# A change to a kernel

A Trainium2 kernel in Tile. Each change is traced through the code before it is run; then its result is given, and at the end why.

## The reference

~~~python
import jax, jax.numpy as jnp
from jax import lax
import numpy as np
D_MODEL = 1024
BATCH = 1
SEQ = 512
DEPTH = 2
CHUNK = 64
N_MIXERS = 2
N_LAYERS_A = (DEPTH + N_MIXERS - 1) // N_MIXERS
N_LAYERS_B = DEPTH // N_MIXERS
CONV_A_WIDTH = 31
CONV_B_WIDTH = 3
N_GROUPS = 4
EXPERTS_PER_GROUP = 8
N_EXPERTS = N_GROUPS * EXPERTS_PER_GROUP
TOP_K = 2
D_EXPERT = D_MODEL // 2
ROUTE_BLOCK = 128
ALPHA = (2.0 * DEPTH) ** 0.25
BETA = (8.0 * DEPTH) ** -0.25
LN_EPS = 1e-5
kernel_name = "hybrid_conv_hmoe_deepnorm_adaln"
def layer_norm(x, g, b):
    xf = x.astype(jnp.float32)
    mu = jnp.mean(xf, axis=-1, keepdims=True)
    var = jnp.mean(jnp.square(xf - mu), axis=-1, keepdims=True)
    y = (xf - mu) * lax.rsqrt(var + LN_EPS)
    return (y * g.astype(jnp.float32) + b.astype(jnp.float32)).astype(x.dtype)
def causal_depthwise_conv(u, w):
    k = w.shape[0]
    return lax.conv_general_dilated(
        u, w[:, None, :].astype(u.dtype), window_strides=(1,), padding=[(k - 1, 0)],
        dimension_numbers=("NWC", "WIO", "NWC"), feature_group_count=u.shape[-1])
def conformer_conv(h, w_in, b_in, w_dw, b_dw, ln_g, ln_b, w_out, b_out):
    a, g = jnp.split(h @ w_in + b_in, 2, axis=-1)
    u = a * jax.nn.sigmoid(g)
    u = causal_depthwise_conv(u, w_dw) + b_dw
    u = jax.nn.silu(layer_norm(u, ln_g, ln_b))
    return u @ w_out + b_out
def short_gated_conv(h, w_in, w_dw, w_out):
    gb, gc, v = jnp.split(h @ w_in, 3, axis=-1)
    u = causal_depthwise_conv(gc * v, w_dw)
    return (gb * u) @ w_out
def hierarchical_moe(h, w_group, b_group, w_router, b_router, w_gate, w_up, w_down):
    bsz, seq, d = h.shape
    t = bsz * seq
    xf = h.reshape(t, d)
    g_logits = (xf @ w_group + b_group).astype(jnp.float32)
    g_probs = jax.nn.softmax(g_logits, axis=-1)
    g_idx = jnp.argmax(g_logits, axis=-1).astype(jnp.int32)
    g_w = jnp.take_along_axis(g_probs, g_idx[:, None], axis=-1)
    e_logits = (xf @ w_router + b_router).astype(jnp.float32).reshape(t, N_GROUPS, EXPERTS_PER_GROUP)
    e_logits = jnp.take_along_axis(e_logits, g_idx[:, None, None], axis=1)[:, 0]
    e_probs = jax.nn.softmax(e_logits, axis=-1)
    top_p, top_e = lax.top_k(e_probs, TOP_K)
    top_p = top_p / jnp.sum(top_p, axis=-1, keepdims=True)
    weights = (g_w * top_p).reshape(-1)
    flat_e = (g_idx[:, None] * EXPERTS_PER_GROUP + top_e.astype(jnp.int32)).reshape(-1)
    n_assign = t * TOP_K
    order = jnp.argsort(flat_e)
    sorted_e = flat_e[order]
    sorted_tok = (order // TOP_K).astype(jnp.int32)
    counts = jnp.zeros((N_EXPERTS,), jnp.int32).at[flat_e].add(1)
    starts = jnp.cumsum(counts) - counts
    padded = (counts + ROUTE_BLOCK - 1) // ROUTE_BLOCK * ROUTE_BLOCK
    pad_ends = jnp.cumsum(padded)
    pad_starts = pad_ends - padded
    dest = pad_starts[sorted_e] + (jnp.arange(n_assign, dtype=jnp.int32) - starts[sorted_e])
    n_slots = n_assign + N_EXPERTS * ROUTE_BLOCK
    n_blocks = n_slots // ROUTE_BLOCK
    slot_tok = jnp.full((n_slots,), t, jnp.int32).at[dest].set(sorted_tok)
    block_start = jnp.arange(n_blocks, dtype=jnp.int32) * ROUTE_BLOCK
    block_e = jnp.minimum(jnp.sum(pad_ends[None, :] <= block_start[:, None], axis=-1), N_EXPERTS - 1)
    x_pad = jnp.concatenate([xf, jnp.zeros((1, d), xf.dtype)], axis=0)
    xb = x_pad[slot_tok].reshape(n_blocks, ROUTE_BLOCK, d)
    def expert_block(args):
        xblk, e = args
        hid = jax.nn.silu(xblk @ w_gate[e]) * (xblk @ w_up[e])
        return hid @ w_down[e]
    yb = lax.map(expert_block, (xb, block_e)).reshape(n_slots, d)
    contrib = weights[order][:, None].astype(xf.dtype) * yb[dest]
    y = jnp.zeros((t, d), xf.dtype).at[sorted_tok].add(contrib)
    return y.reshape(bsz, seq, d)
def setup_inputs(seed: int = 0) -> dict:
    key = jax.random.key(seed)
    ks = jax.random.split(key, 26)
    D, F = D_MODEL, D_EXPERT
    nrm = lambda k, shape, s: jax.random.normal(k, shape, jnp.float32) * s
    return {
        "x": nrm(ks[0], (BATCH, SEQ, D), 1.0),
        "c": nrm(ks[1], (BATCH, D), 1.0),
        "ada_w": nrm(ks[2], (DEPTH, D, 6 * D), 0.5 * D ** -0.5),
        "ada_b": nrm(ks[3], (DEPTH, 6 * D), 0.01),
        "a_w_in": nrm(ks[4], (N_LAYERS_A, D, 2 * D), D ** -0.5),
        "a_b_in": nrm(ks[5], (N_LAYERS_A, 2 * D), 0.01),
        "a_w_dw": nrm(ks[6], (N_LAYERS_A, CONV_A_WIDTH, D), CONV_A_WIDTH ** -0.5),
        "a_b_dw": nrm(ks[7], (N_LAYERS_A, D), 0.01),
        "a_ln_g": 1.0 + nrm(ks[8], (N_LAYERS_A, D), 0.01),
        "a_ln_b": nrm(ks[9], (N_LAYERS_A, D), 0.01),
        "a_w_out": nrm(ks[10], (N_LAYERS_A, D, D), BETA * D ** -0.5),
        "a_b_out": nrm(ks[11], (N_LAYERS_A, D), 0.01),
        "b_w_in": nrm(ks[12], (N_LAYERS_B, D, 3 * D), D ** -0.5),
        "b_w_dw": nrm(ks[13], (N_LAYERS_B, CONV_B_WIDTH, D), CONV_B_WIDTH ** -0.5),
        "b_w_out": nrm(ks[14], (N_LAYERS_B, D, D), BETA * D ** -0.5),
        "mix_ln_g": 1.0 + nrm(ks[15], (DEPTH, D), 0.01),
        "mix_ln_b": nrm(ks[16], (DEPTH, D), 0.01),
        "ffn_ln_g": 1.0 + nrm(ks[17], (DEPTH, D), 0.01),
        "ffn_ln_b": nrm(ks[18], (DEPTH, D), 0.01),
        "r_w_group": nrm(ks[19], (DEPTH, D, N_GROUPS), D ** -0.5),
        "r_b_group": nrm(ks[20], (DEPTH, N_GROUPS), 0.01),
        "r_w_expert": nrm(ks[21], (DEPTH, D, N_EXPERTS), D ** -0.5),
        "r_b_expert": nrm(ks[22], (DEPTH, N_EXPERTS), 0.01),
        "e_w_gate": nrm(ks[23], (DEPTH, N_EXPERTS, D, F), D ** -0.5),
        "e_w_up": nrm(ks[24], (DEPTH, N_EXPERTS, D, F), D ** -0.5),
        "e_w_down": nrm(ks[25], (DEPTH, N_EXPERTS, F, D), BETA * F ** -0.5),
    }
def reference(x, c, ada_w, ada_b, a_w_in, a_b_in, a_w_dw, a_b_dw, a_ln_g, a_ln_b, a_w_out, a_b_out,
              b_w_in, b_w_dw, b_w_out, mix_ln_g, mix_ln_b, ffn_ln_g, ffn_ln_b,
              r_w_group, r_b_group, r_w_expert, r_b_expert, e_w_gate, e_w_up, e_w_down):
    c_act = jax.nn.silu(c)
    for i in range(DEPTH):
        mods = (c_act @ ada_w[i] + ada_b[i])[:, None, :]
        sh_m, sc_m, g_m, sh_f, sc_f, g_f = jnp.split(mods, 6, axis=-1)
        h = x * (1.0 + sc_m) + sh_m
        j = i // N_MIXERS
        if i % N_MIXERS == 0:
            y = conformer_conv(h, a_w_in[j], a_b_in[j], a_w_dw[j], a_b_dw[j],
                               a_ln_g[j], a_ln_b[j], a_w_out[j], a_b_out[j])
        else:
            y = short_gated_conv(h, b_w_in[j], b_w_dw[j], b_w_out[j])
        x = layer_norm(ALPHA * x + (1.0 + g_m) * y, mix_ln_g[i], mix_ln_b[i])
        h = x * (1.0 + sc_f) + sh_f
        y = hierarchical_moe(h, r_w_group[i], r_b_group[i], r_w_expert[i], r_b_expert[i],
                             e_w_gate[i], e_w_up[i], e_w_down[i])
        x = layer_norm(ALPHA * x + (1.0 + g_f) * y, ffn_ln_g[i], ffn_ln_b[i])
    return x
_drawn_inputs = setup_inputs
def setup_inputs(seed=0):
    import zlib
    import numpy as np
    out = dict(_drawn_inputs(seed))
    spreads = {}
    factors = {'a_b_in': 7.358,
     'a_b_dw': 4.652,
     'a_ln_g': 5.368,
     'a_ln_b': 7.573,
     'a_b_out': 3.825,
     'mix_ln_b': 2.744,
     'ffn_ln_g': 2.949,
     'ffn_ln_b': 8.099,
     'r_b_group': 4.645,
     'r_b_expert': 6.759}
    for name, (base, spread) in spreads.items():
        noise = np.random.default_rng([zlib.crc32(name.encode()), seed]).standard_normal(out[name].shape)
        drawn = base * np.exp(spread * noise) if base else spread * noise
        out[name] = __import__('jax').numpy.asarray(drawn.astype(out[name].dtype))
    for name, factor in factors.items():
        out[name] = (out[name] * factor).astype(out[name].dtype)
    return out
~~~

## The kernel

This version passes the check below. Parts that the changes do not touch are left out, as marked.

~~~python
from collections import deque
from contextlib import ExitStack
import concourse.bass as bass
import concourse.tile as tile
from concourse import mybir
from concourse._compat import with_exitstack
F32 = mybir.dt.float32
F32R = mybir.dt.float32r
BF = mybir.dt.bfloat16
I32 = mybir.dt.int32
AF = mybir.ActivationFunctionType
OP = mybir.AluOpType
AX = mybir.AxisListType
ET = mybir.EngineType
D = 1024
SEQ = 512
KD = 8
NQ = 4
DEPTH = 2
NE = 32
NG = 4
CAP = 64
TAPS = 31
ALPHA = (2.0 * DEPTH) ** 0.25
EPS = 1e-5
RING = 6
NW2 = 21
LAST = 3
BIG = 1e30
FAR = 4096.0
PASSES = ((2, 2), (1, 1, 1, 1), (4,), (2, 2), (3, 1), (2, 2), (4,), (2, 2), (2, 2), (3, 1), (4,), (2, 2), (2, 2),
          (2, 2), (4,), (1, 1, 1, 1))
NP = len(PASSES)
SLOTS = [n for p in PASSES for n in p]
FIRST = [sum(len(p) for p in PASSES[:g]) for g in range(NP)]
RANKS = [-2, -1] + [0] * (NE - 2)
for _r, _p in enumerate(sorted(range(2, NE), key=lambda p: (-SLOTS[p], p))):
    RANKS[_p] = _r
STEPS = (0, 2, 2, 2, 2, 1, 1, 0)
TAPS_PE = (0, 0, 0, 0, 0, 0, 0, 10)
TAPS_G = (12, 12, 12, 12, 12, 11, 11, 6)
@with_exitstack
def trunk_kernel(ctx: ExitStack, tc: tile.TileContext, x, c, ada_w, ada_b, a_w_in, a_b_in, a_w_dw, a_b_dw,
# ... lines 44 to 47 left out
    sb = ctx.enter_context(tc.tile_pool(name="sb", bufs=1))
    pp = ctx.enter_context(tc.tile_pool(name="pp", bufs=1, space=bass.MemoryType.PSUM))
    ctx.enter_context(tc.manual_schedule())
    V, S, G, PE = nc.vector, nc.scalar, nc.gpsimd, nc.tensor
    def T(shape, dt, tag, bufs=1):
        return sb.tile(shape, dt, name=tag, tag=tag, bufs=bufs)
    def W(shape, dt=F32):
        return sb.tile(shape, dt, name="w2", tag="w2", bufs=NW2)
    def M(shape, dt=F32):
        return sb.tile(shape, dt, name="w4", tag="w4", bufs=4)
    PB = {"a": 4, "b": 2, "c": 2}
    def P(tag, shape=(128, 512)):
        return pp.tile(list(shape), F32, name="p" + tag, tag=tag, bufs=PB[tag])
    def bc(ap, shape):
        return ap.to_broadcast(shape)
    todo, have = deque(), deque()
    state = {"out": 0}
    ids = {}
    def pump(n=RING):
        while todo and state["out"] < n:
            have.append(todo.popleft()())
            state["out"] += 1
    def unit():
        return have.popleft()
    def done(n=1):
        state["out"] -= n
        pump()
    def R(shape):
        return sb.tile(shape, F32, name="ring", tag="ring", bufs=RING)
    def u_ada(i, r, kp):
        def f():
            t = R([128, 2, 2048])
            nc.sync.dma_start(t, ada_w[i, kp * 256:(kp + 1) * 256, r * 2048:(r + 1) * 2048]
                              .rearrange("(k p) n -> p k n", p=128))
            return t
        return f
    def u_ada1(i, v, kq):
        def f():
            t = R([128, 4, D])
            w = ada_w[i, kq * 512:(kq + 1) * 512, v * D:(v + 1) * D].rearrange("(k p) n -> p k n", p=128)
            for z in (slice(0, 3), slice(3, 4)) if kq else (slice(0, 4),):
                nc.sync.dma_start(t[:, z], w[:, z])
            return t
        return f
    def u_ain(q):
        def f():
            t = R([128, KD, 2, 256])
            for h in (1, 0):
                nc.sync.dma_start(t[:, :, h, :], a_w_in[0, :, h * D + q * 256:h * D + q * 256 + 256]
                                  .rearrange("(k p) n -> p k n", p=128))
            return t
        return f
    def u_bin(nb):
        def f():
            t = R([128, 3, KD, 128])
            for z, part in enumerate((1, 2, 0)):
                nc.sync.dma_start(t[:, z], b_w_in[0, :, part * D + nb * 128:part * D + nb * 128 + 128]
                                  .rearrange("(k p) n -> p k n", p=128))
            return t
        return f
    def u_out(w, h):
        def f():
            t = R([128, 4, D])
            nc.sync.dma_start(t, w[h * 512:(h + 1) * 512, :].rearrange("(k p) n -> p k n", p=128))
            return t
        return f
    def experts(i, g):
        if g == 0:
            return [slice(0, 1), slice(1, 2)]
        if (i, g) not in ids:
            ids[i, g] = [bass.ds(nc.values_load(ids[i][:1, p:p + 1], engines=[ET.SP], min_val=0, max_val=NE - 1), 1)
                         for p in range(FIRST[g], FIRST[g] + len(PASSES[g]))]
        return ids[i, g]
    def u_gu(i, g, u):
        def f():
            n = 4 // len(PASSES[g])
            t = R([128, 4 // n, n, 2, 512])
            for s, e in enumerate(experts(i, g)):
                for z, w in enumerate((e_w_gate, e_w_up)):
                    nc.sync.dma_start(t[:, s, :, z, :], w[i, e, u * n * 128:(u + 1) * n * 128, :]
                                      .rearrange("o (k p) n -> p (o k) n", p=128))
            return t
        return f
    def u_dn(i, g, u):
        def f():
            n = 4 // len(PASSES[g])
            t = R([128, 4 // n, n, D])
            for s, e in enumerate(experts(i, g)):
                nc.sync.dma_start(t[:, s], e_w_down[i, e, u * n * 128:(u + 1) * n * 128, :]
                                  .rearrange("o (k p) n -> p (o k) n", p=128))
            return t
        return f
    def q_ada(i, r):
        return [u_ada(i, r, kp) for kp in range(4)]
    todo += [u_ada1(0, 1, 0), u_ada1(0, 1, 1), u_ain(0), u_ada1(0, 0, 0), u_ada1(0, 0, 1)]
    rest = deque(q_ada(0, 1) + q_ada(0, 2) + q_ada(1, 0))
    for nb, n in enumerate(STEPS):
        todo += [u_ain(nb // 2)] if nb and nb % 2 == 0 else []
        todo += [rest.popleft() for _ in range(n)]
    for i in range(DEPTH):
        if i == 1:
            todo += [u_bin(nb) for nb in range(3)] + [u_ada1(1, 4, 0), u_ada1(1, 4, 1)] + [u_bin(nb) for nb in range(3, KD)]
        else:
            todo += list(rest)[:-1]
        todo += [u_out((a_w_out, b_w_out)[i][0], h) for h in range(2)]
        todo += [u_ada1(1, 5, 0), u_ada1(1, 5, 1)] if i else list(rest)[-1:] + q_ada(1, 1)
        for g in range(NP):
            n = len(PASSES[g])
            todo += [u_gu(i, g, u) for u in range(2 * n)] + [u_dn(i, g, u) for u in range(n)]
    rows = [W([128, 128]) for _ in range(5)]
    RC = {}
    def prow(E, t, r, ap):
        n = ap.shape[0]
        E.dma_start(rows[t][r:r + n, :], ap)
        return r + n
    r = prow(nc.sync, 0, 0, c.rearrange("o (r p) -> (o r) p", p=128))
    prow(nc.sync, 0, r, ada_b.rearrange("l (r p) -> (l r) p", p=128))
    X = T([128, NQ, D], F32, "X")
    nc.sync.dma_start(X, x[0].rearrange("(q p) d -> p q d", p=128))
    pump(1)
    r = 0
    for name, ap in (("b_in", a_b_in), ("b_dw", a_b_dw), ("ln_g", a_ln_g), ("ln_b", a_ln_b), ("b_out", a_b_out),
                     ("mg", mix_ln_g), ("mb", mix_ln_b), ("fg", ffn_ln_g), ("fb", ffn_ln_b)):
        RC[name] = r
        r = prow(nc.sync, 1, r, ap.rearrange("l (r p) -> (l r) p", p=128))
        if name == "b_out":
            pump(2)
# ... lines 175 to 179 left out
    def half(q, h):
        return X[:, q, h * 512:(h + 1) * 512]
    def load_router(i):
        t = W([128, KD, NG + NE])
        S.dma_start(t[:, :, :NG], r_w_group[i].rearrange("(k p) n -> p k n", p=128))
        S.dma_start(t[:, :, NG:], r_w_expert[i].rearrange("(k p) n -> p k n", p=128))
        return t
    def fold_router(i, rw, aff, off):
        p = P("c")
        for k in range(KD):
            PE.matmul(p[:, :NG + NE], bc(off[:, k:k + 1], [128, 128]), rw[:, k, :], start=k == 0, stop=k == KD - 1)
        V.tensor_add(rb[:, i, :], rb[:, i, :], p[:, :NG + NE])
        V.tensor_mul(rw, rw, bc(aff[:, :, None], [128, KD, NG + NE]))
    IOTA = dict(allow_small_or_imprecise_dtypes=True)
    jp = W([128, 128], I32)
    G.iota(jp, pattern=[[1, 128]], base=0, channel_multiplier=-1)
    ident = T([128, 128], F32, "ident")
    V.tensor_scalar(ident, jp, 0.0, None, op0=OP.is_equal)
    before = T([128, 128], BF, "before")
    V.tensor_scalar(before, jp, 0.0, None, op0=OP.is_gt)
# ... lines 200 to 206 left out
    U = T([128, KD * SEQ], F32, "RC")
# ... lines 208 to 217 left out
    G.iota(ecol[:, 0:1], pattern=[[0, 1]], base=0, channel_multiplier=1, **IOTA)
    V.tensor_scalar(ecol[:, 1:2], ecol[:, 0:1], -1.0, float(NE), op0=OP.mult, op1=OP.add)
    V.tensor_scalar(ecol[:, 2:3], ecol[:, 0:1], 2.0, None, op0=OP.is_ge)
    V.tensor_scalar(ecol[:, 3:4], ecol[:, 0:1], 2.0, 0.0, op0=OP.subtract, op1=OP.min)
# ... lines 222 to 227 left out
    for kind in set(PASSES):
        if len(kind) > 1:
            t = side[kind] = T([128, len(kind)], F32, "side%d" % (len(side),))
            V.memset(t, 0.0)
            o = 0
            for s, n in enumerate(kind):
                for _ in range(n):
                    V.memset(t[o:o + 32, s:s + 1], 1.0)
                    o += 32
    rb = T([128, DEPTH, NG + NE], F32, "rb")
    for i in range(DEPTH):
        G.dma_start(rb[:, i, :NG], bc(r_b_group[i:i + 1, :], [128, NG]))
        G.dma_start(rb[:, i, NG:], bc(r_b_expert[i:i + 1, :], [128, NE]))
    colA = T([128, 104], F32, "colA")
    colP = T([128, n1], F32, "colP")
    dwc = W([128, TAPS * 8])
    dwb = T([128, 24], F32, "dwb")
    def columns(t, n, dst):
        p = P("b")
        PE.transpose(p[:, :n], rows[t][:n, :], ident[:n, :n])
        V.tensor_copy(dst, p[:, :n])
    def pcol(name, j, n=1):
        return colP[:, RC[name] + j:RC[name] + j + n]
# ... lines 251 to 253 left out
    cw = W([128, KD, 32])
    V.tensor_copy(cw, bc(cact[:, :, None], [128, KD, 32]))
    mods = [T([128, 48], F32, f"mods{i}") for i in range(DEPTH)]
    class Ada:
        def __init__(self, i, v, tag, n=2):
            self.i, self.v, self.n, self.tag, self.k, self.p = i, v, n, tag, 0, None
        def step(self, n=1):
            for _ in range(n):
                if self.p is None:
                    self.p = P(self.tag, (128, 256 * self.n))
                w = unit()
                c = 256 * self.n
                for kk in range(4 // self.n):
                    for j in range(4):
                        PE.matmul(self.p[32 * j:32 * j + 32, :], cw[:, self.k, :], w[:, kk, j * c:(j + 1) * c],
                                  start=self.k == 0, stop=self.k == KD - 1)
                    self.k += 1
                done()
            return self
        def copy(self):
            self.s = W([128, 256 * self.n])
            S.activation(self.s, self.p, AF.Copy)
            return self
        def finish(self):
# ... lines 278 to 281 left out
            o = self.v * 8
            z = slice(o, o + 4 * n)
            V.tensor_add(mods[i][:, z].rearrange("p (j b) -> p b j", b=n),
                         q.rearrange("p (b j r) -> p b j r", b=n, r=32)[:, :, :, 0],
                         colA[:, 8 + i * 48:][:, z].rearrange("p (j b) -> p b j", b=n))
            for v in (1, 2, 4, 5):
                if self.v <= v < self.v + self.n:
                    V.tensor_scalar(mod(i, v), mod(i, v), 1.0, None, op0=OP.add)
    def mod(i, v):
        return mods[i][:, v * 8:v * 8 + 8]
    def affine(g, b, sc, sh):
        a = T([128, KD], F32, "affA", 2)
        o = T([128, KD], F32, "affB", 2)
        V.tensor_mul(a, g, sc)
        V.tensor_mul(o, b, sc)
        V.tensor_add(o, o, sh)
        return a, o
    def row(cols, scale=1.0, tag="b"):
        res = []
        for h in range(2):
            p = P(tag)
            for b in range(4):
                PE.transpose(p[:, b * 128:(b + 1) * 128], bc(cols[:, h * 4 + b:h * 4 + b + 1], [128, 128]), ident)
            res.append(W([128, 512]))
            S.activation(res[h], p, AF.Copy, scale=scale)
        return res
    def split(hi, lo, x, E=None):
        S.activation(hi, x, AF.Copy)
        (E or V).tensor_sub(lo, x, hi.bitcast(F32))
    def mm3(p, ah, al, bh, bl, start, stop):
        PE.matmul(p, ah, bh, start=start, stop=False)
        PE.matmul(p, ah, bl, start=False, stop=False)
        PE.matmul(p, al, bh, start=False, stop=stop)
    def spread(halves, then=None):
        st = T([128, 2, 6], F32, "bst", 2)
        for h in range(2):
            V.bn_stats(st[:, h, :], halves[h])
        mv = T([128, 4], F32, "mv", 2)
        V.bn_aggr(mv[:, 0:2], st)
        if then:
            then()
        S.activation(mv[:, 2:3], mv[:, 1:2], AF.Sqrt, bias=epst, scale=1.0)
        return mv
    def invert(mv):
        V.reciprocal(mv[:, 2:3], mv[:, 2:3])
        V.tensor_scalar(mv[:, 3:4], mv[:, 0:1], mv[:, 2:3], -1.0, op0=OP.mult, op1=OP.mult)
    def ln(q, then=None):
        mv = spread([half(q, 0), half(q, 1)], then)
        invert(mv)
        for h in range(2):
            S.activation(half(q, h), half(q, h), AF.Identity, bias=mv[:, 3:4], scale=mv[:, 2:3])
    def to_channels(q, a, o):
        res = []
        for h in range(2):
# ... lines 336 to 340 left out
            for b in range(4):
                k = h * 4 + b
                if h == 0:
                    S.activation(t[:, b, :], p[:, b, :], AF.Identity, bias=o[:, k:k + 1], scale=a[:, k:k + 1])
                else:
                    V.tensor_scalar(t[:, b, :], p[:, b, :], a[:, k:k + 1], o[:, k:k + 1], op0=OP.mult, op1=OP.add)
            res.append(t)
        return res
    def scale_rows(q, a, o):
        for h in range(2):
            G.tensor_mul(half(q, h), half(q, h), a[h])
            G.tensor_add(half(q, h), half(q, h), o[h])
    class Out:
        def __init__(self, grow):
            self.w, self.grow, self.ws, self.u, self.ready = [unit(), unit()], grow, {}, {}, -1
        def fold(self, k):
            self.ws[k] = []
            for h in range(2):
                z = self.w[k // 4][:, k % 4, h * 512:(h + 1) * 512]
                G.tensor_mul(z, z, self.grow[h])
                hi = W([128, 512], F32R)
                S.activation(hi, z, AF.Copy)
                self.ws[k].append((hi, W([128, 512], F32R), z))
        def low(self, k):
            self.ready = k
            for hi, lo, z in self.ws[k]:
                V.tensor_sub(lo, z, hi.bitcast(F32))
            if k % 4 == 3:
                done()
        def early(self, k, u):
            t = W([128, 512], F32R), W([128, 512], F32R)
            split(*t, u)
            self.u[k] = t
        def run(self, uT, pre, uh, ul, extra, turn, copies, logits, choose, fill):
            def u(k):
                if k not in self.u:
                    pre(k)
                    S.activation(uh[:, k, :], uT[k // 2][:, k % 2, :], AF.Copy)
            def u_low(k):
                if k not in self.u:
                    V.tensor_sub(ul[:, k, :], uT[k // 2][:, k % 2, :], uh[:, k, :].bitcast(F32))
                    self.u[k] = uh[:, k, :], ul[:, k, :]
            def prod(k, q, halves=(0, 1)):
                qs = slice(q * 128, (q + 1) * 128)
                ukh, ukl = self.u[k]
                for h in halves:
                    mm3(acc[q, h], ukh[:, qs], ukl[:, qs], *self.ws[k][h][:2], start=k == 0, stop=k == KD - 1)
# ... lines 388 to 396 left out
            for k in range(KD):
                if k + 2 < KD:
                    self.fold(k + 2)
                    u(k + 2)
                if k + 1 < KD:
                    u_low(k + 1)
                    if k + 1 > self.ready:
                        self.low(k + 1)
                if extra and k == KD - 3:
                    for q in range(NQ):
                        extra(q)
                if k < KD - LAST:
                    for q in range(NQ):
                        prod(k, q)
            for q in range(NQ):
                if q < 3:
                    for k in last:
                        prod(k, q)
                    if q == 2:
                        turn(0)
                else:
                    for h in range(2):
                        for k in last:
                            prod(k, q, (h,))
                        if h == 0:
                            turn(1)
                for h in range(2):
                    V.scalar_tensor_tensor(half(q, h), half(q, h), ALPHA, acc[q, h], op0=OP.mult, op1=OP.add)
                ln(q, (lambda: copies(q - 2)) if q >= 2 else None)
            turn(2)
            copies(2)
            logits(0)
            logits(1)
            fill.step()
            turn(3)
            copies(3)
            choose(0, 2)
            logits(2)
            logits(3)
            choose(2, 4)
            fill.step(2 * fill.n - 1).copy()
    xT = [M([128, 2, SEQ]) for _ in range(4)]
    for k in range(KD):
        p = P("a")
        for q in range(NQ):
            PE.transpose(p[:, q * 128:(q + 1) * 128], X[:, q, k * 128:(k + 1) * 128], ident)
        if k % 2:
            S.activation(xT[k // 2][:, k % 2, :], p, AF.Copy)
        else:
            V.tensor_copy(xT[k // 2][:, k % 2, :], p)
    Ada(0, 1, "b", 1).step(2).copy().finish()
    hT = T([128, KD, SEQ], F32, "RB")
    for k in range(KD):
        if k % 3 == 2:
            S.activation(hT[:, k, :], xT[k // 2][:, k % 2, :], AF.Copy, scale=mod(0, 1)[:, k:k + 1])
        else:
            V.tensor_scalar(hT[:, k, :], xT[k // 2][:, k % 2, :], mod(0, 1)[:, k:k + 1], None, op0=OP.mult)
    def columns_of_taps():
        for t, n, dst in ((1, n1, colP), (2, 128, dwc[:, :128]), (3, 120, dwc[:, 128:]), (4, 24, dwb)):
            columns(t, n, dst)
    class Shift:
        def spread(self):
            self.c = W([128, KD, 32])
            V.tensor_copy(self.c, bc(mod(0, 0)[:, :, None], [128, KD, 32]))
        def step(self, w):
            p = P("b", (128, 128))
            for k in range(KD):
                for j in range(4):
                    PE.matmul(p[32 * j:32 * j + 32, :], self.c[:, k, :], w[:, k, j // 2, j % 2 * 128:j % 2 * 128 + 128],
                              start=k == 0, stop=k == KD - 1)
            self.s = W([128, 128])
            S.activation(self.s, p, AF.Copy)
        def finish(self):
            q = P("b", (128, 128))
            PE.transpose(q, self.s, ident)
            V.tensor_add(shb.rearrange("p (h e) -> p h e", h=2), q.rearrange("p (h e r) -> p h e r", h=2, r=32)[:, :, :, 0],
                         pcol("b_in", 0, 16).rearrange("p (h e) -> p h e", h=2)[:, :, :2])
    uT = [M([128, 2, SEQ]) for _ in range(4)]
    vt = [uT[k // 2][:, k % 2, :] for k in range(KD)]
    def conv(nb):
        u = ut[nb]
        def src(j):
            return u[:, j:j + SEQ], dwc[:, j * 8 + nb:j * 8 + nb + 1]
        ne, ng = TAPS_PE[nb], TAPS_G[nb]
        vp = W([128, 512])
        for j in range(ng):
            a, wj = src(j)
            z = W([128, 512]) if j else vp
            S.activation(z, a, AF.Copy, scale=wj)
            if j:
# ... lines 487 to 492 left out
        for n, j in enumerate(range(ng + ne, TAPS)):
            a, wj = src(j)
            if n == 1 and nb >= 2:
                V.scalar_tensor_tensor(acc[n], a, wj, m0, op0=OP.mult, op1=OP.subtract)
            elif n < 2:
                V.tensor_scalar(acc[n], a, wj, 0.0 if n else pcol("b_dw", nb), op0=OP.mult, op1=OP.add)
            else:
                V.scalar_tensor_tensor(acc[n % 2], a, wj, acc[n % 2], op0=OP.mult, op1=OP.add)
        if nb == KD - 1:
            V.tensor_add(vp, vp, acc[1])
            V.tensor_add(vp, vp, pe)
            V.tensor_add(vt[nb], vp, acc[0])
        else:
            t = W([128, 512])
            V.tensor_copy(t, acc[1])
# ... lines 508 to 512 left out
    def build_diag(nb):
        diag[nb] = [W([128, 4, 128]) for _ in range(0, TAPS_PE[nb], 4)]
        for j in range(TAPS_PE[nb]):
            t = TAPS_G[nb] + j
            S.activation(diag[nb][j // 4][:, j % 4, :], ident, AF.Copy, scale=dwc[:, t * 8 + nb:t * 8 + nb + 1])
    def moments(k):
        sq = W([128, 512])
        S.activation(sq, vt[k], AF.Square)
        for z, src in enumerate((vt[k], sq)):
            for q in range(NQ):
                PE.matmul(pm[32 * q:32 * q + 32, z, :], mw[:, 32 * q:32 * q + 32], src[:, q * 128:(q + 1) * 128],
                          start=k == 0 and z == 0, stop=k == KD - 1 and z == 1)
    def gate(nb):
        pg, pa = pga[nb]
        b = shb if nb < 2 else pcol("b_in", 0, 16)
        sg = W([128, 512])
        S.activation(sg, pg, AF.Sigmoid, bias=b[:, 2 + nb:3 + nb] if nb < 2 else b[:, 8 + nb:9 + nb], scale=1.0)
        V.scalar_tensor_tensor(ut[nb][:, TAPS - 1:], pa, b[:, nb:nb + 1], sg, op0=OP.add, op1=OP.mult)
    first, share, pga = Ada(0, 0, "b", 1), Shift(), {}
    rounds = [Ada(0, 2, "c"), Ada(0, 4, "c"), Ada(1, 0, "c")]
    full = None
    w = None
    for nb in range(KD):
        if nb % 2 == 0:
            w = unit()
        s = slice((nb % 2) * 128, (nb % 2) * 128 + 128)
        pg, pa = pga[nb] = P("a"), P("a")
        for p, h in ((pg, 1), (pa, 0)):
# ... lines 541 to 588 left out
        if nb == 3:
            grow = row(mod(0, 2), tag="a")
            gbc = T([128, KD], F32, "cact")
            V.scalar_tensor_tensor(gbc, pcol("b_out", 0, 8), 1.0 / ALPHA, mod(0, 2), op0=OP.mult, op1=OP.mult)
        if nb == 4:
            gb = row(gbc, tag="a")
# ... lines 595 to 599 left out
    moments(KD - 2)
    rnd = rounds[0]
    moments(KD - 1)
    S.activation(warm, epst, AF.Sqrt)
    mm = W([128, 4, 128])
    S.activation(mm[:, 0], pm[:, 0], AF.Square)
    V.tensor_copy(mm[:, 1], pm[:, 0])
    V.tensor_sub(mm[:, 0], pm[:, 1], mm[:, 0])
    S.activation(mm[:, 2], mm[:, 0], AF.Sqrt, bias=epst, scale=1.0)
    S.activation(warm, epst, AF.Silu)
    V.reciprocal(mm[:, 2], mm[:, 2])
    V.scalar_tensor_tensor(mm[:, 3], mm[:, 1], -1.0, mm[:, 2], op0=OP.mult, op1=OP.mult)
    rnd.step()
    aff, off = affine(pcol("mg", 0, 8), pcol("mb", 0, 8), mod(0, 4), mod(0, 3))
    res = Out(grow)
    res.fold(0)
    rsb = [W([128, 512]) for _ in range(2)]
    for z in range(2):
        pr = P("a")
        for q in range(NQ):
            PE.matmul(pr[:, q * 128:(q + 1) * 128], pick[:, q, :], mm[:, 2 + z], start=True, stop=True)
        if z:
            V.tensor_copy(rsb[z], pr)
        else:
            S.activation(rsb[z], pr, AF.Copy)
    fold_router(0, rw, aff, off)
    rnd.step()
    def add_bias(q):
        for h in range(2):
            G.tensor_add(half(q, h), half(q, h), gb[h])
    def conv_norm(k):
        V.tensor_mul(vt[k], vt[k], rsb[0])
        V.tensor_add(vt[k], vt[k], rsb[1])
        S.activation(vt[k], vt[k], AF.Silu, bias=pcol("ln_b", k), scale=pcol("ln_g", k))
    pre = conv_norm
    for i in range(DEPTH):
        L = W([128, NQ, NG + NE])
        O = T([128, NQ, NE], BF, "r_O")
        r4 = T([128, 7, NQ], F32, "r_4")
        gm, m1, m2, gw, w1, rest, kk = [r4[:, n, :] for n in range(7)]
        nh, nl = T([128, KD, SEQ], F32R, "RB"), T([128, KD, SEQ], F32R, "RC")
        flex = Ada(1, 5, "c", 1) if i else Ada(1, 2, "c")
        def b4(ap, n):
            return bc(ap[:, :, None], [128, NQ, n])
        hr = {}
        def turn(q):
            hr[q] = [P("b", (128, 4, 128)) for _ in range(2)]
            for k in range(KD):
                PE.transpose(hr[q][k // 4][:, k % 4, :], X[:, q, k * 128:(k + 1) * 128], ident)
        def copies(q):
            for h in range(2):
                t = W([128, 4, 128])
                if h and q == NQ - 1:
                    V.tensor_copy(t, hr[q][h])
                else:
                    S.activation(t, hr[q][h], AF.Copy)
                hr[q][h] = t
        def logits(q):
            p = P("a")
            for k in range(KD):
                PE.matmul(p[:, :3 * (NG + NE)].rearrange("p (r n) -> p r n", r=3), hr[q][k // 4][:, k % 4, :],
                          bc(rw[:, k, None, :], [128, 3, NG + NE]), start=k == 0, stop=k == KD - 1)
            V.tensor_add(L[:, q, :], p[:, :NG + NE], rb[:, i, :])
        o1, o2 = W([128, NQ, NE]), W([128, NQ, NE])
        Lg, Le = L[:, :, :NG], L[:, :, NG:]
        go = T([128, NQ, NG], F32, "r_go")
        def first_max(dst, m, src, kk):
            sh = list(src.shape)
            V.tensor_reduce(m, src, axis=AX.X, op=OP.max)
            V.tensor_tensor(dst, src, bc(m[:, :, None], sh), op=OP.is_equal)
            V.tensor_mul(dst, dst, bc(rev[:, None, NE - sh[2]:], sh))
            V.tensor_reduce(kk, dst, axis=AX.X, op=OP.max)
            V.tensor_tensor(dst, dst, bc(kk[:, :, None], sh), op=OP.is_equal)
        def choose(q0, q1):
            z = slice(q0, q1)
            first_max(go[:, z], gm[:, z], Lg[:, z], kk[:, z])
            V.tensor_scalar(go[:, z], go[:, z], -1.0, BIG, op0=OP.add, op1=OP.mult)
            Leg = Le[:, z].rearrange("p q (g e) -> p q g e", g=NG)
            V.tensor_add(Leg, Leg, bc(go[:, z, :, None], [128, q1 - q0, NG, NE // NG]))
            first_max(o1[:, z], m1[:, z], Le[:, z], kk[:, z])
            V.scalar_tensor_tensor(Le[:, z], o1[:, z], -BIG, Le[:, z], op0=OP.mult, op1=OP.add)
            first_max(o2[:, z], m2[:, z], Le[:, z], kk[:, z])
            V.tensor_add(O[:, z], o1[:, z], o2[:, z])
        res.run(uT, pre, nh, nl, None if i else add_bias, turn, copies, logits, choose, flex)
        for q in range(NQ):
            qs = slice(q * 128, (q + 1) * 128)
            split(nh[:, :, qs], nl[:, :, qs], X[:, q, :].rearrange("p (k n) -> p k n", n=128), G)
        cnt = P("b")
        for q in range(NQ):
            PE.matmul(cnt[:, :NE], ones_b, O[:, q, :], start=q == 0, stop=q == NQ - 1)
        cntc = P("b")
        for q in range(NQ):
            PE.matmul(cntc[:NE, :1], O[:, q, :], ones_b[:, :1], start=q == 0, stop=q == NQ - 1)
        pos = P("a", (128, NQ, 128))
        for q in range(NQ):
            for j in range(q):
                PE.matmul(pos[:, q, :NE], ones_b, O[:, j, :], start=j == 0, stop=False)
            PE.matmul(pos[:, q, :NE], before, O[:, q, :], start=q == 0, stop=True)
        VW = W([128, 2, NQ, NE])
        V.scalar_tensor_tensor(VW[:, 0], pos[:, :, :NE], FAR, O, op0=OP.add, op1=OP.mult)
        V.tensor_scalar(VW[:, 0], VW[:, 0], -FAR, None, op0=OP.add)
        def hits(dst, e):
            V.tensor_tensor(dst, bc(slot[:, None, :dst.shape[2]], dst.shape), bc(e[:, :, None], dst.shape),
                            op=OP.is_equal)
        def onehot(t, g, at):
            o = s = 0
            while s < len(PASSES[g]):
                n = PASSES[g].count(PASSES[g][s])
                c = 32 * PASSES[g][s]
                e = FIRST[g] + s
                sh = [128, t.shape[1], n, c]
                V.tensor_tensor(t[:, :, o:o + n * c].rearrange("p q (n c) -> p q n c", c=c),
                                bc(slot[:, None, None, :c], sh), bc(at[:, :, e:e + n, None], sh), op=OP.is_equal)
                s += n
                o += n * c
        def single(g, at, dt):
            t = W([128, NQ, 128], dt)
            onehot(t, g, at)
            return t, None
        def pair(Q, at):
            if Q == NP // 2:
                return single(NP - 1, at, F32R)
            t = [W([128, 2, 256], F32R) for _ in range(2)]
            for h in range(2):
                for j in range(2):
                    onehot(t[h][:, :, j * 128:j * 128 + 128], 2 * Q - 1 + j, at[:, 2 * h:2 * h + 2])
            return t
        def oh(Q, q, j=None):
            if ohs[Q][1] is None:
                return ohs[Q][0][:, q, :]
            r = ohs[Q][q // 2][:, q % 2, :]
            return r if j is None else r[:, j * 128:j * 128 + 128]
        def xe(Q, k, j=None):
            r = xes[Q][k // 4][:, k % 4, :]
            return r if j is None or Q % (NP // 2) == 0 else r[:, j * 128:j * 128 + 128]
        def gather(Q, k0):
            p = P("c", (128, 2, 256))
            n = 128 if Q % (NP // 2) == 0 else 256
            for k in (k0, k0 + 1):
                z = slice(k * 128, k * 128 + 128)
                for q in range(NQ):
                    if Q == 0:
# ... lines 742 to 744 left out
                    if n == 128:
                        o = bc(o[:, None, :], [128, 2, 128])
                    for part, src in enumerate((nh, nl)):
                        PE.matmul(p[:, k - k0], src[:, k, q * 128:(q + 1) * 128], o, start=q == 0 and part == 0,
                                  stop=q == NQ - 1 and part == 1)
            k = k0
            S.activation(xe(Q, k), p[:, 0, :n], AF.Identity, bias=off[:, k:k + 1], scale=aff[:, k:k + 1])
            k = k0 + 1
            V.tensor_scalar(xe(Q, k), p[:, 1, :n], aff[:, k:k + 1], off[:, k:k + 1], op0=OP.mult, op1=OP.add)
        ohs = [single(0, VW[:, 0], F32)]
        xes = [[W([128, 4, 128]) for _ in range(2)]]
        rk = W([NE, 3, NE])
        kc = T([NE, 2], F32, "r_kc")
        V.memset(rk[:, 1, :], 1.0)
        V.scalar_tensor_tensor(rk[:, 0, :], cnt[:NE, :NE], 2.0 * NE, rev[:NE, :], op0=OP.mult, op1=OP.add)
        V.scalar_tensor_tensor(kc[:, 1:2], cntc[:NE, :1], 2.0 * NE, ecol[:, 1:2], op0=OP.mult, op1=OP.add)
        S.activation(kc[:, 0:1], cntc[:NE, :1], AF.Copy)
        V.scalar_tensor_tensor(rk[:, 2, 2:], rk[:, 0, 2:], kc[:, 1:2], rk[:, 1, 2:], op0=OP.is_gt, op1=OP.mult,
                               accum_out=kc[:, 1:2])
        V.tensor_scalar(kc[:, 1:2], kc[:, 1:2], ecol[:, 2:3], ecol[:, 3:4], op0=OP.mult, op1=OP.add)
        perm = rk[:, 0, :]
        V.tensor_scalar(perm, rank, kc[:, 1:2], None, op0=OP.is_equal)
        def by_expert(z):
            p = P("a")
            for q in range(NQ):
                PE.transpose(p[:NE, q * 128:(q + 1) * 128], VW[:, z, q, :], ident)
            t = W([NE, 512])
            S.activation(t, p[:NE, :], AF.Copy)
            return t
        def by_place(t, tag):
            p = P("a", (128, NQ, 128))
            for q in range(NQ):
                PE.matmul(p[:, q, :NE], t[:, q * 128:(q + 1) * 128], perm, start=True, stop=True)
            d = T([128, NQ, NE], F32, tag)
            V.tensor_copy(d, p[:, :, :NE])
            return d
        t = by_expert(0)
        gather(0, 0)
        gather(0, 2)
        Vd = by_place(t, "Vd")
        pid = P("a")
        PE.matmul(pid[:1, :NE], ecol[:, 0:1], perm, start=True, stop=True)
        PE.matmul(pid[:1, NE:2 * NE], kc[:, 0:1], perm, start=True, stop=True)
        ids[i] = T([1, NE], I32, "ids")
        V.tensor_copy(ids[i], pid[:1, :NE])
        nbf = W([1, 2, NE, 8])
        V.tensor_tensor(nbf[:, 0], bc(lim[:, None, :], [1, NE, 8]), bc(cap[:, :, None], [1, NE, 8]), op=OP.add)
        V.tensor_tensor(nbf[:, 1], bc(pid[:1, NE:2 * NE, None], [1, NE, 8]), nbf[:, 0], op=OP.is_gt)
        nbi = T([1, NE + 1], I32, "nbi")
        ge = T([128, NQ, NG], F32, "r_ge")
        V.tensor_sub(ge, Lg, b4(gm, NG))
        S.activation(ge, ge, AF.Exp)
        V.tensor_sub(m2, m2, m1)
        S.activation(m2, m2, AF.Exp)
        V.tensor_reduce(gw, ge, axis=AX.X, op=OP.add)
        V.reciprocal(gw, gw)
        V.tensor_scalar(w1, m2, 1.0, None, op0=OP.add)
        V.reciprocal(w1, w1)
        V.tensor_mul(w1, w1, gw)
        V.tensor_mul(m2, m2, w1)
        V.tensor_mul(o1, o1, b4(w1, NE))
        V.tensor_mul(o2, o2, b4(m2, NE))
        V.tensor_add(VW[:, 1], o1, o2)
        def counts():
            nbs = W([1, NE + 1])
            V.tensor_reduce(nbs[:, :NE], nbf[:, 1], axis=AX.X, op=OP.add)
            V.tensor_reduce(nbs[:, NE:], nbs[:, :NE], axis=AX.X, op=OP.max)
            V.tensor_copy(nbi, nbs)
        def cmat(ohq, C=None):
            p = P("c")
            for q in range(NQ):
                PE.transpose(p[:, q * 128:(q + 1) * 128], ohq(q), ident)
            if C is None:
                C = W([128, 512], F32R)
            S.activation(C, p, AF.Copy)
            return C
        def slot_weights(ohq, e, kind):
            n = len(kind)
            p = P("c")
            for q in range(NQ):
                PE.matmul(p[:, :n], ohq(q), Wd[:, q, e:e + n], start=q == 0, stop=q == NQ - 1)
            w = T([128, 5], F32, "ws", 4)
            if n == 1:
                V.tensor_copy(w[:, 4:5], p[:, :1])
            else:
                V.scalar_tensor_tensor(w[:, :n], p[:, :n], 1.0, side[kind], op0=OP.mult, op1=OP.mult,
                                       accum_out=w[:, 4:5])
            return w[:, 4:5]
        def add_out(q, d, p):
            V.tensor_add(half(q, d), half(q, d), p)
        def combine(pend, j):
            if pend is not None:
                C, ys = pend
                q, d = divmod(j, 2)
                p = P("b")
                for z in range(2):
                    PE.matmul(p, C[:, q * 128:(q + 1) * 128], ys[d][z], start=z == 0, stop=z == 1)
                add_out(q, d, p)
        def block(e, rest, eid, tiles):
            (C, yh, yl, oh), (xa, xb), ox, wt = tiles
            t = oh.rearrange("p (q c) -> p q c", q=NQ)
            for s in range(2):
                hits(t[:, :, s * CAP:(s + 1) * CAP], rest)
            w = slot_weights(lambda q: t[:, q, :].bitcast(F32), e, (4,))
            cmat(lambda q: t[:, q, :].bitcast(F32), C)
            for h, xt in enumerate((xa, xb)):
                p = P("c")
# ... lines 852 to 883 left out
            for d in range(2):
                z = slice(d * 64, d * 64 + 64)
                V.scalar_tensor_tensor(xa[z], p[z], w[z], GF[d][z], op0=OP.mult, op1=OP.mult)
            split(yh, yl, xa)
            for q in range(NQ):
                for d in range(2):
                    p = P("b")
                    z = slice(d * 64, d * 64 + 64)
                    for j in range(2):
                        PE.matmul(p, C[z, q * 128:(q + 1) * 128], (yh, yl)[j][z], start=j == 0, stop=j == 1)
                    add_out(q, d, p)
        def blocks(j):
            return nc.values_load(nbi[:1, j:j + 1], min_val=0, max_val=SEQ // CAP)
        def beyond():
            most = blocks(NE)
            with tc.If(most > 0):
                tiles = ([W([128, 512], F32R) for _ in range(4)], [W([128, 512]) for _ in range(2)],
                         [W([128, 4, 128]) for _ in range(2)], M([128, 2, 512]))
                for e in range(NE):
                    n = blocks(e)
                    with tc.If(n > 0):
                        eid = bass.ds(nc.values_load(ids[i][:1, e:e + 1], engines=[ET.Activation], min_val=0,
                                                     max_val=NE - 1), 1)
                        V.tensor_scalar(rest, Vd[:, :, e], float(CAP - 32 * SLOTS[e]), None, op0=OP.add)
                        with tc.For_i(0, n):
                            V.tensor_scalar(rest, rest, -float(CAP), None, op0=OP.add)
                            block(e, rest, eid, tiles)
        sums = {}
        def residual(q, tag):
            sums[q] = [P(tag), P(tag)]
            for d in range(2):
                PE.matmul(sums[q][d], ident, half(q, d), start=True, stop=False)
        pend = None
        for g, kind in enumerate(PASSES):
            Q, j = (g + 1) // 2, (g + 1) % 2
            ns = len(kind)
            per = 4 // ns
            cols, o = [], 0
            for n in kind:
                cols.append((32 * o, 32 * (o + n)))
                o += n
            ohq = lambda q: oh(Q, q, j).bitcast(F32)
            final = g == NP - 1 and i == DEPTH - 1
            if g == NP - 1:
                beyond()
            pgu = [P("a"), P("a")]
            for k in range(KD):
# ... lines 931 to 947 left out
                if g == 0:
# ... lines 949 to 958 left out
                    elif k == 6:
                        GF = row(mod(i, 5))
                if i == DEPTH - 1 and g == NP - 1 and k == 6:
                    arow, brow = row(pcol("fg", i * 8, 8)), row(pcol("fb", i * 8, 8))
                if k == 5:
                    ws = slot_weights(ohq, FIRST[g], kind)
                    C = cmat(ohq)
# ... lines 966 to 971 left out
            def ahead(n):
                if Q < NP // 2:
                    first = g == max(0, 2 * Q - 1)
                    if first and n == 0:
                        xes.append([M([128, 4, 256]) if Q + 1 < NP // 2 else W([128, 4, 128]) for _ in range(2)])
                    for k0 in (4 * n, 4 * n + 2) if Q == 0 else (4 * j + 2 * n,):
                        gather(Q + 1, k0)
            ahead(0)
# ... lines 980 to 986 left out
            for f in range(4):
# ... lines 988 to 990 left out
                if g == NP - 1 and f == 3:
                    order.sort(key=lambda t: t[1])
                for d, s in order:
                    a, b = cols[s]
# ... lines 995 to 1001 left out
            for d in range(2):
                y = W([128, 512])
                V.scalar_tensor_tensor(y, pd[d], ws, GF[d], op0=OP.mult, op1=OP.mult)
                yh, yl = W([128, 512], F32R), W([128, 512], F32R)
                split(yh, yl, y)
# ... lines 1007 to 1015 left out
        if i == DEPTH - 1:
            C, ys = pend
            mvs = {}
            for n in range(NQ + 1):
# ... lines 1020 to 1030 left out
                for h in range(2):
                    t = half(q, h)
                    if h == 0 or q == NQ - 1:
                        V.scalar_tensor_tensor(t, sums[q][h], mv[:, 0:1], arow[h], op0=OP.subtract, op1=OP.mult)
                        V.scalar_tensor_tensor(t, t, mv[:, 2:3], brow[h], op0=OP.mult, op1=OP.add)
                    else:
# ... lines 1037 to 1046 left out
        def channels(q):
            qs = slice(q * 128, (q + 1) * 128)
            for h, t in enumerate(to_channels(q, aff, off)):
                split(hh[:, 4 * h:4 * h + 4, qs], hl[:, 4 * h:4 * h + 4, qs], t, G)
        def weights(w, parts, E=None):
            res = []
            for z, h in parts:
                s = W([128, 4, 128], F32R), W([128, 4, 128], F32R)
                split(*s, w[:, z, 4 * h:4 * h + 4, :], E)
                res.append(s)
            return res
        def products(z, qs):
            for k in range(KD):
                wh, wl = ws[2 * z + k // 4]
                mm3(pw[z][:, qs], wh[:, k % 4, :], wl[:, k % 4, :], hh[:, k, qs], hl[:, k, qs], start=k == 0,
                    stop=k == KD - 1)
# ... lines 1063 to 1120 left out
_INS = ['x', 'c', 'ada_w', 'ada_b', 'a_w_in', 'a_b_in', 'a_w_dw', 'a_b_dw', 'a_ln_g', 'a_ln_b', 'a_w_out', 'a_b_out',
        'b_w_in', 'b_w_dw', 'b_w_out', 'mix_ln_g', 'mix_ln_b', 'ffn_ln_g', 'ffn_ln_b', 'r_w_group', 'r_b_group',
        'r_w_expert', 'r_b_expert', 'e_w_gate', 'e_w_up', 'e_w_down']
_OUTS = [((1, 512, 1024), 'float32')]
def kernel(**inputs):
# ... lines 1126 to 1132 left out
    for name in _INS:
        a = _np.ascontiguousarray(inputs[name])
        arrays[f"in_{name}_dram"] = a
        args.append(nc.dram_tensor(f"in_{name}_dram", a.shape, _mybir.dt.from_np(a.dtype), kind="ExternalInput").ap())
    for i, (shape, dtype) in enumerate(_OUTS):
        dt = _mybir.dt.from_np(_np.dtype(dtype))
        args.append(nc.dram_tensor(f"out_{i}_dram", shape, dt, kind="ExternalOutput").ap())
# ... lines 1140 to 1145 left out
~~~

## The check

Each version is built for the chip and then run in the instruction-level simulator with its race detector on. The run must end, and the outputs must be finite and agree with the reference within bounds. A version can fail by a data race, a semaphore race, a deadlock, NaN or inf, wrong values, a read of memory that it has not written, or a refusal by the build. The simulator fills memory that was never written with NaN and refuses most reads of bytes that still belong to an earlier tile. Tile gives a tile its slot at its first write; tiles of one tag take their slots in the order in which the code first writes them, while other ready work may be reordered; a deadlock over slots is found when the kernel is built. The race detector takes semaphore waits and drains, with what follows from them, as order. Queue order serves between TensorE's matmuls and transposes, except in the row-tile case below; on another engine it does not order a compute instruction's write after an earlier compute instruction's read, whatever the distance. It also counts as data races, when nothing orders them, two engines on one PSUM bank and 32-partition quadrant, reads included; two matmuls from different row tiles of one tiling mode into one bank and quadrant; and two Pool instructions in which different Q7 cores both read or both write the same 16 partitions, the cores being counted from each operand's start partition. A wait on an engine's compute instruction covers its earlier compute instructions. Most reads of SBUF or PSUM bytes last written under another tensor's name are refused, padding included.

## Change 1, to the kernel above

~~~diff
--- before.py
+++ after.py
@@ -430,10 +430,9 @@
             fill.step()
             turn(3)
             copies(3)
-            choose(0, 2)
             logits(2)
             logits(3)
-            choose(2, 4)
+            choose()
             fill.step(2 * fill.n - 1).copy()
     xT = [M([128, 2, SEQ]) for _ in range(4)]
     for k in range(KD):
@@ -633,14 +632,20 @@
         S.activation(vt[k], vt[k], AF.Silu, bias=pcol("ln_b", k), scale=pcol("ln_g", k))
     pre = conv_norm
     for i in range(DEPTH):
-        L = W([128, NQ, NG + NE])
+        small = W([128, 512])
+        def part(o, *shape):
+            n = 1
+            for d in shape:
+                n *= d
+            t = small[:, o:o + n]
+            return t if len(shape) == 1 else t.rearrange("p (a b) -> p a b", a=shape[0])
+        go, ge = part(144, NQ, NG), part(160, NQ, NG)
+        m1, m2, w1, kk = [part(176 + 16 * n, NQ, NG) for n in range(4)]
+        gm, gw, kg = [part(240 + 4 * n, NQ) for n in range(3)]
         O = T([128, NQ, NE], BF, "r_O")
-        r4 = T([128, 7, NQ], F32, "r_4")
-        gm, m1, m2, gw, w1, rest, kk = [r4[:, n, :] for n in range(7)]
+        rest = T([128, NQ], F32, "rest")
         nh, nl = T([128, KD, SEQ], F32R, "RB"), T([128, KD, SEQ], F32R, "RC")
         flex = Ada(1, 5, "c", 1) if i else Ada(1, 2, "c")
-        def b4(ap, n):
-            return bc(ap[:, :, None], [128, NQ, n])
         hr = {}
         def turn(q):
             hr[q] = [P("b", (128, 4, 128)) for _ in range(2)]
@@ -659,27 +664,33 @@
             for k in range(KD):
                 PE.matmul(p[:, :3 * (NG + NE)].rearrange("p (r n) -> p r n", r=3), hr[q][k // 4][:, k % 4, :],
                           bc(rw[:, k, None, :], [128, 3, NG + NE]), start=k == 0, stop=k == KD - 1)
-            V.tensor_add(L[:, q, :], p[:, :NG + NE], rb[:, i, :])
+            V.tensor_add(Lg[:, q, :], p[:, :NG], rb[:, i, :NG])
+            V.tensor_add(Ew[:, q, :], p[:, NG:NG + NE], rb[:, i, NG:])
         o1, o2 = W([128, NQ, NE]), W([128, NQ, NE])
-        Lg, Le = L[:, :, :NG], L[:, :, NG:]
-        go = T([128, NQ, NG], F32, "r_go")
+        Lg, Ew = part(0, NQ, NG), part(16, NQ, NE)
+        El, e1, e2 = [t.rearrange("p q (g e) -> p (q g) e", g=NG) for t in (Ew, o1, o2)]
+        Fl = lambda t: t.rearrange("p a b -> p (a b)")
         def first_max(dst, m, src, kk):
             sh = list(src.shape)
             V.tensor_reduce(m, src, axis=AX.X, op=OP.max)
+            yield
             V.tensor_tensor(dst, src, bc(m[:, :, None], sh), op=OP.is_equal)
+            yield
             V.tensor_mul(dst, dst, bc(rev[:, None, NE - sh[2]:], sh))
+            yield
             V.tensor_reduce(kk, dst, axis=AX.X, op=OP.max)
+            yield
             V.tensor_tensor(dst, dst, bc(kk[:, :, None], sh), op=OP.is_equal)
-        def choose(q0, q1):
-            z = slice(q0, q1)
-            first_max(go[:, z], gm[:, z], Lg[:, z], kk[:, z])
-            V.tensor_scalar(go[:, z], go[:, z], -1.0, BIG, op0=OP.add, op1=OP.mult)
-            Leg = Le[:, z].rearrange("p q (g e) -> p q g e", g=NG)
-            V.tensor_add(Leg, Leg, bc(go[:, z, :, None], [128, q1 - q0, NG, NE // NG]))
-            first_max(o1[:, z], m1[:, z], Le[:, z], kk[:, z])
-            V.scalar_tensor_tensor(Le[:, z], o1[:, z], -BIG, Le[:, z], op0=OP.mult, op1=OP.add)
-            first_max(o2[:, z], m2[:, z], Le[:, z], kk[:, z])
-            V.tensor_add(O[:, z], o1[:, z], o2[:, z])
+        def choose():
+            for _ in zip(first_max(e1, Fl(m1), El, Fl(kk)), first_max(go, gm, Lg, kg)):
+                pass
+            V.scalar_tensor_tensor(Ew, o1, -BIG, Ew, op0=OP.mult, op1=OP.add)
+            for _ in first_max(e2, Fl(m2), El, Fl(kk)):
+                pass
+            V.tensor_add(O, o1, o2)
+            V.tensor_mul(by_group(O), by_group(O), bc(go[:, :, :, None], [128, NQ, NG, NE // NG]))
+        def by_group(t):
+            return t.rearrange("p q (g e) -> p q g e", g=NG)
         res.run(uT, pre, nh, nl, None if i else add_bias, turn, copies, logits, choose, flex)
         for q in range(NQ):
             qs = slice(q * 128, (q + 1) * 128)
@@ -791,8 +802,7 @@
         V.tensor_tensor(nbf[:, 0], bc(lim[:, None, :], [1, NE, 8]), bc(cap[:, :, None], [1, NE, 8]), op=OP.add)
         V.tensor_tensor(nbf[:, 1], bc(pid[:1, NE:2 * NE, None], [1, NE, 8]), nbf[:, 0], op=OP.is_gt)
         nbi = T([1, NE + 1], I32, "nbi")
-        ge = T([128, NQ, NG], F32, "r_ge")
-        V.tensor_sub(ge, Lg, b4(gm, NG))
+        V.tensor_sub(ge, Lg, bc(gm[:, :, None], [128, NQ, NG]))
         S.activation(ge, ge, AF.Exp)
         V.tensor_sub(m2, m2, m1)
         S.activation(m2, m2, AF.Exp)
@@ -800,10 +810,11 @@
         V.reciprocal(gw, gw)
         V.tensor_scalar(w1, m2, 1.0, None, op0=OP.add)
         V.reciprocal(w1, w1)
-        V.tensor_mul(w1, w1, gw)
+        V.tensor_mul(go, go, bc(gw[:, :, None], [128, NQ, NG]))
+        V.tensor_mul(w1, w1, go)
         V.tensor_mul(m2, m2, w1)
-        V.tensor_mul(o1, o1, b4(w1, NE))
-        V.tensor_mul(o2, o2, b4(m2, NE))
+        V.tensor_mul(by_group(o1), by_group(o1), bc(w1[:, :, :, None], [128, NQ, NG, NE // NG]))
+        V.tensor_mul(by_group(o2), by_group(o2), bc(m2[:, :, :, None], [128, NQ, NG, NE // NG]))
         V.tensor_add(VW[:, 1], o1, o2)
         def counts():
             nbs = W([1, NE + 1])
~~~

### Trace

1. The hunks in order.
 - `run`: the two `choose(a, b)` calls become one `choose()` after `logits(3)`.
 - Layer setup: `L`, `r_4` and `b4` go. A `small` tile of tag `w2`, [128, 512] F32, is cut by `part`. `rest` becomes its own tile.
 - `logits`: one add into `L` becomes two, into `Lg` and `Ew`. Tag `r_go` goes.
 - `first_max`: becomes a generator with four `yield`s.
 - `choose`: the experts' maximum is taken per group, zipped with the groups' maximum. `O` is masked by `go` at the end.
 - Weights: `ge` lives in `small`. `w1` and `m2` become [128, 4, 4] and are masked by `go`.

2. Do the pieces of `small` overlap?
 - `Lg` is 0 to 16, `Ew` 16 to 144, `go` 144 to 160 and `ge` 160 to 176.
 - `m1, m2, w1, kk` start at 176, 192, 208 and 224, and end at 240.
 - `gm, gw, kg` start at 240, 244 and 248, and end at 252.
 - All are disjoint and lie below 512, so a write to one leaves the others alone.

3. Slots of `w2`. `small` takes the place of `L` in the order: both are first written in `logits(0)`, before `o1` and `o2`. Its last printed reads are those of `w1` and `m2` in the two `by_group` products, where `o1` and `o2` are also still alive. No `W` tile is first written between the old last read of `L` (the `ge` subtraction) and those products: `nbf` comes before them and `nbs` after. The slot is held a little longer, with no new allocation waiting inside that stretch in the printed lines.

4. `logits` writes `Lg[:, q, :]` from `p[:, :NG]` and `Ew[:, q, :]` from `p[:, NG:NG + NE]`. At q = 0 and q = 3 the ranges together are the old 36 columns. Each VectorE add has one PSUM input and one SBUF input, and the PSUM page of the Trainium skill allows one tensor input from PSUM. The output is fp32 in SBUF. Every element of `Lg` and `Ew` is written before `choose()` runs, which closes the question of unwritten bytes here.

5. Shapes in `choose`.
 - `El` is [128, 16, 8], the view `p (q g) e` of `Ew`. `e1` and `e2` are the same view of `o1` and `o2`.
 - `Fl(m1)` and `Fl(kk)` are [128, 16], as a reduction over the last axis needs.
 - `sh[2]` is 8, so `rev[:, None, 24:]` broadcasts over 16 rows. For `Lg`, `sh[2]` is 4 and `rev[:, None, 28:]` is used.
 - `go` and `Lg` are [128, 4, 4]; `gm` and `kg` are [128, 4].
 The shapes agree.

6. Does the interleaving run every statement of both generators? `first_max` has five stretches: reduce; is_equal; multiply by `rev`; reduce into `kk`; and the last is_equal after the fourth `yield`. The line is `for _ in zip(first_max(e1, ...), first_max(go, gm, Lg, kg)): pass`.
 - Trip 1: zip advances the first generator (max into `m1`), then the second (max into `gm`).
 - Trip 2: both is_equal instructions are issued.
 - Trip 3: both products with `rev`.
 - Trip 4: both reductions, into `kk` and `kg`.
 - Trip 5: zip advances the first generator. It issues the last is_equal on `e1` and then returns, which raises StopIteration. zip ends at once and never advances the second generator.
 So `V.tensor_tensor(dst, dst, bc(kk...), op=OP.is_equal)` is never issued for `go`. `kg` is written and never read.

7. The lone loop `for _ in first_max(e2, Fl(m2), El, Fl(kk))` runs to exhaustion, its fifth stretch included. `e1` and `e2` are therefore proper 0/1 one-hots per group. Only `go` is unfinished.

8. What does `go` hold? It is the equality mask times `rev[28:]`. The line that fills `rev` is left out, but `ecol[:, 1:2]` is `-e + NE` and stands opposite `rev` in the rank comparison, where equal counts are broken by it. This fits `rev[j] = 32 - j`, so the last four columns are 4, 3, 2, 1. In any case the tie-break needs distinct values, and four distinct values cannot all be 1. With group 0 chosen, `go` is (4, 0, 0, 0); group 1 gives 3, group 2 gives 2, and only group 3 gives 1.

9. Following it into `O`: `V.tensor_mul(by_group(O), by_group(O), bc(go...))` leaves 4, 3, 2 or 1 at the chosen experts, exact in BF. `cnt` and `pos` sum `O`, so counts and positions are scaled. Then `VW[:, 0] = (pos + FAR) * O - FAR`. For a group 0 token with pos 5 this is 4 · 4101 − 4096 = 12308, where 5 was meant. `onehot` compares it with slot numbers below 128, and `hits` compares `rest`, the position less small offsets, with slot numbers; neither matches. Tokens of groups 0, 1 and 2 are thus dropped from their experts. Group 3 tokens keep their positions.

10. Following it into the weights: `V.tensor_mul(go, go, bc(gw...))` and `w1 * go` scale the weights by the same 4, 3 or 2. The dropped one-hots lose those weights anyway, so the MoE contribution of most tokens is missing.

11. Could NaN, a bound or a hang come before the end? `o1 * -BIG + Ew` is finite. `gw` sums exponentials of `Lg - gm`, at least 1 since the maximum gives exp(0). `m2 - m1` is at most 0, so `w1` is at least 1 before its reciprocal. The inflated counts pass through `nbf`, whose eight comparisons keep `nbi` at or below 8 = SEQ // CAP, the bound of `blocks`. The rank keys stay distinct through `rev`, so `perm` stays a permutation and `ids` stay in range. More blocks may run in `beyond`, a finite number. `block` is partly left out.

12. Remaining places. `rest` is first written by `V.tensor_scalar(rest, Vd...)` in `beyond`, before `block` reads it. The 4-D broadcast [128, NQ, NG, 8] has the form of the removed `Leg` add. `by_group`, `Lg` and `Ew` are all bound before `res.run` calls the closures. No printed line still uses `L`, `Le` or `b4`.

13. Weighing: the missing final is_equal on `go` is certain on every schedule, since it is never issued. Nothing printed fails earlier. The forecast is a run that ends with finite outputs far from the reference, since tokens of three groups out of four lose their expert outputs in both layers.

Verdict before the run: it gives wrong values (chance of passing: 3 in 100).

### Result

The version gave wrong values.

~~~text
output 0 (1, 512, 1024): relative error 1.811e-01 (under 2e-2 is asked for); farthest at (0, 464, 87): -4.150285720825195 for -0.39961275458335876
~~~

## Trying a fix

Step 6 found it: `zip` stops before `first_max(go, gm, Lg, kg)` issues its last is_equal, so `go` keeps its `rev` factors. That fits relative error 1.811e-01 against 2e-2, farthest at (0, 464, 87). A repair can let both generators reach their fifth stretch.

~~~diff
--- before.py
+++ after.py
@@ -682,4 +682,5 @@
             yield
             V.tensor_tensor(dst, dst, bc(kk[:, :, None], sh), op=OP.is_equal)
+            yield
         def choose():
             for _ in zip(first_max(e1, Fl(m1), El, Fl(kk)), first_max(go, gm, Lg, kg)):
~~~

With a fifth `yield`, trip 5 of `zip` issues the last is_equal for both `e1` and `go`; when trip 6 ends, nothing is left behind it. The lone loop over `e2` still runs out. `go` becomes a 0/1 mask, so `O` and the weights keep only the chosen group. No tile or allocation is added. What remains is a second fault that the scaled `go` hid, for instance in the longer life of `small`; the printed arithmetic shows none. Chance of passing: 93 in 100.

The patched version passed the check.

The pass confirms that the missing `is_equal` on `go` was the only fault this check could see; the patched version was not run on a chip. The patch cures it: both last comparisons are now issued, with the interleaving and the rest of the change kept and nothing given up. Python's `zip_longest` in place of `zip` in `choose`, or an explicit comparison of `go` with `kg` after that loop, should serve as well.

## Why change 1 failed

The deciding rule is Python's: `zip` ends as soon as one generator is exhausted and does not resume the ones after it, so whatever follows their last `yield` is lost. Before the change `first_max` was a plain function, whose five instructions were all issued at each call. The instruction is absent from the program, so a chip would compute the same wrong routing (not run).

The trace in hindsight. Step 6 decided it, running `zip` trip by trip to the fifth, where the second generator is left suspended. Step 9 is false in "a group 0 token with pos 5": `pos` sums the scaled `O`, so for a group 0 expert it is a multiple of 4. A meant position of 5 gives `pos` 20 and 4 · 4116 − 4096 = 12368, not 12308; the token is dropped all the same. Step 8 rested on a guess at `rev`, whose fill is left out, and step 11 touched `beyond` and the partly printed `block`. The first result settles the doubt of step 11: the run ended with finite outputs. The patched version, which adds one `yield`, passes with the `small` layout and the slot order of steps 2 and 3 unchanged.

To carry over. When a change turns helpers into generators and interleaves them with `zip`, count the code after the last `yield`: the first generator to finish ends the loop, and every other one stays suspended where it is, so that the rest of its code is never issued.
